# A change to a kernel

A Trainium2 kernel in raw Bass. Each change is traced through the code before it is run; then its result is given, and at the end why.

## The inputs

From the reference program:

~~~python
D_MODEL = 1024
BATCH = 1
SEQ = 1024
DEPTH = 1
D_MIX = D_MODEL
D_PLE = 256
DA = D_MIX // 2
HA = 4
DA_V = DA // HA
DA_QK = DA_V // 2
DB = D_MIX - DA
HB = 16
DB_H = DB // HB
D_IN = 3 * DA + 3 * DB
GRID_W = 64
WIN_R = 8
WIN_C = 16
Q_COLS = 16
K_COLS = 32
ROPE_THETA = 10000.0
EPS = 1e-6
Q_BLOCK = 128
NEG = -1e30
N_GROUPS = 4
EXPERTS_PER_GROUP = 8
N_EXPERTS = N_GROUPS * EXPERTS_PER_GROUP
TOP_K = 2
D_EXPERT = 512
MOE_BLOCK = 128
DEPTH_2 = 2
CHUNK = 64
D_MIX_2 = D_MODEL
D_RET = D_MIX_2 // 2
D_SB = D_MIX_2 - D_RET
RET_HEADS = 4
RET_HEAD_DIM = D_RET // RET_HEADS
SB_HEADS = 8
SB_HEAD_DIM = D_SB // SB_HEADS
ROPE_BASE = 10000.0
ADA_SCALE = 0.2
SPLIT_SIZES = [D_RET] * 4 + [D_SB] * 4
D_IN_2 = sum(SPLIT_SIZES)
_drawn_inputs = setup_inputs
def setup_inputs(seed=0):
    out = dict(first_inputs(seed))
    for name, value in second_inputs(seed + 1).items():
        if name != "x":
            out[name + "_2"] = value
    return out
def setup_inputs(seed=0):
    import zlib
    import numpy as np
    out = dict(_drawn_inputs(seed))
    spreads = {}
    factors = {'g_qa': 2.821,
     'g_ka': 2.707,
     'lam_q1': 2.734,
     'lam_k2': 6.045,
     'g_sub': 3.097,
     'g_qb': 8.0,
     'g_kb': 8.0,
     'rpb': 3.646,
     'g_ffn': 2.7,
     'g_plg': 8.0,
     'g_ple': 6.71,
     'norm_g_2': 8.0,
     'b_ada_2': 4.494,
     'final_g_2': 2.797}
    for name, (base, spread) in spreads.items():
        noise = np.random.default_rng([zlib.crc32(name.encode()), seed]).standard_normal(out[name].shape)
        drawn = base * np.exp(spread * noise) if base else spread * noise
        out[name] = __import__('jax').numpy.asarray(drawn.astype(out[name].dtype))
    for name, factor in factors.items():
        out[name] = (out[name] * factor).astype(out[name].dtype)
    return out
~~~

## The kernel

This version passes the check below. Parts that the changes do not touch are left out, as marked.

~~~python
import concourse.bass as bass
import numpy as np
from concourse import mybir
from contextlib import ExitStack
F = mybir.dt.float32
R = mybir.dt.float32r
BF = mybir.dt.bfloat16
I32 = mybir.dt.int32
ACT = mybir.ActivationFunctionType
ALU = mybir.AluOpType
X = mybir.AxisListType.X
P = 128
SEQ = 1024
DM = 1024
NT = SEQ // P
KT = DM // P
CH = 512
EPS = 1e-6
BIG = 1e30
class Scope:
# ... lines 21 to 27 left out
    def sb(self, name, shape, dt=F):
        return self.stack.enter_context(self.nc.sbuf_tensor(f"{self.tag}_{name}", shape, dt))
# ... lines 30 to 45 left out
def dense_phase(nc, k, tag, src, w, dst, kinds, gain=None, shift=None, rope=None, head=None,
# ... lines 47 to 62 left out
    with ExitStack() as stack:
# ... lines 64 to 71 left out
        psT = [k.ps[:, b:b + 2, :].rearrange("p b n -> p (b n)") for b in (0, 4)]
# ... lines 73 to 82 left out
            junk = s.sb("junk", [P, DM], BF)
# ... lines 84 to 164 left out
        def _(act):
# ... lines 166 to 176 left out
            def take_turned(half):
                if turned is not None:
                    cols = slice(half * CH, (half + 1) * CH)
                    act.copy(xh[:, NK:, cols], turned[:, :, cols]).then_inc(t_hi, 1)
# ... lines 181 to 240 left out
        def _(dve):
# ... lines 242 to 245 left out
            def scale(t, p):
# ... lines 247 to 260 left out
            def take(t, p):
                dve.wait_ge(x_hi, t + 1)
                cols = bass.ds(t * P, P)
                dve.tensor_tensor(xl[:, 0:NK, cols], psT[p][:, 0:NK * P].rearrange("p (k n) -> p k n", k=NK),
                                  xh[:, 0:NK, cols].bitcast(F), ALU.subtract).then_inc(x_lo, 1)
            def take_turned(half):
                if turned is not None:
                    cols = slice(half * CH, (half + 1) * CH)
                    dve.wait_ge(t_hi, half + 1)
                    dve.tensor_tensor(xl[:, NK:, cols], turned[:, :, cols], xh[:, NK:, cols].bitcast(F), ALU.subtract).then_inc(t_lo, 1)
# ... lines 271 to 367 left out
        def _(pe):
            def turn(t):
                p = t % 2
                if norm:
                    pe.wait_ge(x_ready, t + 1)
                else:
                    pe.wait_ge(x_loaded[p], 16 * (t // 2 + 1))
                if t >= 2:
                    pe.wait_ge(x_lo, t - 1)
                for kt in range(NK):
                    last = pe.transpose(psT[p][:, kt * P:(kt + 1) * P], x[p][:, kt * P:(kt + 1) * P], k.ident[:])
                last.then_inc(x_turned, 1)
# ... lines 380 to 407 left out
N_GROUPS, PER_GROUP, TOP_K, D_EXPERT = 4, 8, 2, 512
N_EXPERTS = N_GROUPS * PER_GROUP
# ... lines 410 to 416 left out
def router_phase(nc, k, src, gain, w_rg, w_re, consts, logit_fold, token_ids, p_src, w_ple, g_ple, ple):
# ... lines 418 to 421 left out
    with ExitStack() as stack:
        s = Scope(nc, "rt", stack)
        x = [s.sb(f"x{q}", [P, DM]) for q in range(XB)]
        junk = s.sb("junk", [P, DM], BF)
# ... lines 426 to 451 left out
        blocks, upto, first = (s.sb(n, [P, N_EXPERTS]) for n in ("blocks", "upto", "first"))
# ... lines 453 to 456 left out
        psT = [k.ps[:, b:b + 2, :].rearrange("p b n -> p (b n)") for b in (0, 6)]
# ... lines 458 to 564 left out
        def _(pe):
            def turn(t):
                pe.wait_ge(x_ready, t + 1)
                if t >= 2:
                    pe.wait_ge(x_out, t - 1)
                for kt in range(KT):
                    last = pe.transpose(psT[t % 2][:, kt * P:(kt + 1) * P], x[t % XB][:, kt::KT], k.ident[:])
                last.then_inc(x_turned, 1)
# ... lines 573 to 626 left out
        def _(dve):
# ... lines 628 to 677 left out
            dve.tensor_tensor(gd[:], gl, spread(gmax[:], N_GROUPS), ALU.subtract).then_inc(gd_done, 1)
# ... lines 679 to 688 left out
            dve.tensor_tensor(dtop[:], top[1][:], top[0][:], ALU.subtract).then_inc(dtop_done, 1)
# ... lines 690 to 695 left out
            dve.tensor_tensor(both[:], M[0][:], M[1][:], ALU.add).then_inc(ahead_done, 1)
            dve.wait_ge(cleared, 2)
            for t in range(NT):
                dve.wait_ge(ahead_done, t + 1)
                dve.tensor_tensor(ahead[:, t + 1, :], ahead[:, t, :], both[:, t, :], ALU.add).then_inc(ahead_done, 1)
# ... lines 701 to 708 left out
            for i in range(TOP_K):
                dve.tensor_copy(tok[:, i, :, 2].bitcast(F), slot_w[:, i, :]).then_inc(weights_laid, 1)
# ... lines 711 to 737 left out
def expert_phase(nc, k, w1, w3, w2, h, after):
    HK = KT // 2
    YK = D_EXPERT // P
# ... lines 741 to 743 left out
    HM, YM = D_EXPERT // 4 * 3, DM // 4 * 3
    HQ, YQ = D_EXPERT // 4, DM // 4
    with ExitStack() as stack:
# ... lines 747 to 801 left out
        def _(pool):
            def hand_over(of, to):
                pool.tensor_tensor(to[:, 0:2], of[:, 0:2], nothing[:, 0:2], ALU.add).then_inc(copied, 1)
                pool.wait_ge(copied, 1)
                pool.sem_clear(copied)
            def load_idx(n):
                pool.dma_start(idx[:], k.slot_rows[bass.ds(n * BR, BR), :]).then_inc(idx_loaded, 16)
            def load_row(n):
                pool.dma_start(row[:], k.slot_rows[bass.ds(n * BR, BR), :]).then_inc(row_loaded, 16)
            def gather(n):
# ... lines 812 to 815 left out
                pool.indirect_dma_start(out=xg[:], out_offset=None, in_=k.xn[:, :],
                                        in_offset=bass.IndirectOffsetOnAxis(ap=idx_own[:, 0:1], axis=0)).then_inc(gathered, 16)
            def scatter(n):
# ... lines 819 to 823 left out
                pool.indirect_dma_start(out=h[:, :], out_offset=bass.IndirectOffsetOnAxis(ap=row_own[:, 1:2], axis=0),
                                        in_=y[:], in_offset=None, compute_op=ALU.add).then_inc(stored, 16)
# ... lines 826 to 859 left out
        def _(act):
            def take_x(n):
# ... lines 862 to 864 left out
                act.copy(xT[:].rearrange("p b k n -> p b (k n)"), psX).then_inc(x_taken, 1)
            def gate(n):
                act.wait_ge(h_used, 4 * n + 2)
                if not isinstance(n, int) or n > 0:
                    act.wait_ge(hid_ready, n)
                act.activation(act1[:], psH[0], ACT.Silu).then_inc(silu_done, 1)
            def take_hid(n):
                act.wait_ge(hid_turned, n + 1)
                if not isinstance(n, int) or n > 0:
                    act.wait_ge(y_used, 2 * n)
                act.copy(hT[:].rearrange("p k n -> p (k n)"), psHT).then_inc(hid_taken, 1)
# ... lines 876 to 881 left out
            with act.Fori(1, N2 + 2) as n:
# ... lines 883 to 886 left out
        def _(dve):
            def combine(n):
                dve.wait_ge(silu_done, n + 1)
                dve.wait_ge(h_used, 4 * n + 4)
                if not isinstance(n, int) or n > 0:
                    dve.wait_ge(hid_turned, n)
                for g in range(GROUPS):
                    dve.tensor_tensor(hid[group(g), HM:], psH[1][BR:P, g * HQ:(g + 1) * HQ], act1[BR:P, g * HQ:(g + 1) * HQ], ALU.mult)
                dve.tensor_tensor(hid[:, 0:HM], psH[1][0:BR, :], act1[0:BR, :], ALU.mult).then_inc(hid_ready, 1)
            def take_y(n):
                dve.wait_ge(y_used, 2 * n + 2)
                if not isinstance(n, int) or n > 0:
# ... lines 899 to 904 left out
                dve.tensor_scalar(y[:], y[:], row[:, 2:3].bitcast(F), None, ALU.mult).then_inc(y_out, 1)
            N2 = blocks_less_2(dve)
            combine(0)
            with dve.Fori(1, N2 + 2) as n:
                combine(n)
# ... lines 910 to 912 left out
        def _(pe):
            def turn_x(n):
                pe.wait_ge(gathered, 16 * (n + 1))
                if not isinstance(n, int) or n > 0:
                    pe.wait_ge(x_taken, n)
                for kt in range(KT):
                    last = pe.transpose(psX[:, kt // HK, kt % HK * BR:(kt % HK + 1) * BR], xg[:].rearrange("p (n k) -> p k n", k=KT)[:, kt, :],
                                        k.ident[0:BR, 0:BR])
                last.then_inc(x_turned, 1)
            def up(n):
                pe.wait_ge(x_taken, n + 1)
                if not isinstance(n, int) or n > 0:
                    pe.wait_ge(hid_ready, n)
                for j in range(4):
                    pe.wait_ge(h_loaded[j], 16 * (n + 1))
                    o = psH[j // 2]
                    for q in range(HK):
                        kt = (j % 2) * HK + q
                        first, end = kt == 0, kt == KT - 1
                        tokens = [xT[:, kt // HK, kt % HK, group(g)] for g in range(GROUPS)]
                        for g in range(GROUPS):
                            pe.matmul(o[group(g), :], tokens[g], wh[j][:, q, 0:HM], start=first, stop=end)
                        for g in range(GROUPS):
                            last = pe.matmul(o[BR:P, g * HQ:(g + 1) * HQ], tokens[g], wh[j][:, q, HM:], start=first and g == 0, stop=end,
                                             skip_group_check=True)
                    last.then_inc(h_used, 1)
            def turn_hid(n):
                pe.wait_ge(hid_ready, n + 1)
                if not isinstance(n, int) or n > 0:
                    pe.wait_ge(hid_taken, n)
                for q in range(YK):
                    last = pe.transpose(psHT[:, q * BR:(q + 1) * BR], hid[:].rearrange("p (n k) -> p k n", k=YK)[:, q, :], k.ident[0:BR, 0:BR])
                last.then_inc(hid_turned, 1)
            def down(n):
                pe.wait_ge(hid_taken, n + 1)
                if not isinstance(n, int) or n > 0:
                    pe.wait_ge(y_out, n)
                for j in range(2):
                    pe.wait_ge(y_loaded[j], 16 * (n + 1))
                    for i in range(HY):
                        q = j * HY + i
                        first, end = q == 0, q == YK - 1
                        for half in range(2):
                            cols = slice(0, CH) if half == 0 else slice(CH, YM)
                            for g in range(GROUPS):
                                pe.matmul(psY[group(g), cols], hT[:, q, group(g)], wy[j][:, i, cols], start=first, stop=end)
                            for g in ((0, 1), (2,))[half]:
                                last = pe.matmul(psY[BR:P, g * YQ:(g + 1) * YQ], hT[:, q, group(g)], wy[j][:, i, YM:], start=first and g != 1,
# ... lines 961 to 963 left out
            turn_x(0)
            up(0)
            turn_x(1)
            turn_hid(0)
            with pe.Fori(1, N2 + 2) as n:
                up(n)
                turn_x(n + 1)
                down(n - 1)
                turn_hid(n)
            down(N2 + 1)
HA, DQK, DV = 4, 64, 128
LAM_INIT = 0.8 - 0.6
def diff_attention_phase(nc, k, proj, dst, lams, g_sub, rpb, c, w_ada, b_ada, norm_g, mod):
    TILES = HA * NT
# ... lines 978 to 985 stand in the diff
        o_all = s.sb("o_all", [P, NT, HA * DV])
        junk = s.sb("junk", [P, DV])
        neg_max = [s.sb(f"neg_max{c}", [P, 1]) for c in range(2)]
        total = [[s.sb(f"total{c}_{b}", [P, 1]) for b in range(2)] for c in range(2)]
        inv, inv_1 = [s.sb(f"inv{b}", [P, 1]) for b in range(2)], s.sb("inv_1", [P, 1])
        coef = s.sb("coef", [P, 1])
        sq, ms, sd, rs = (s.sb(n, [P, TILES]) for n in ("sq", "ms", "sd", "rs"))
        lam_b = [s.sb(f"lam{i}", [P, DQK]) for i in range(4)]
        dots, edots, neg_lam = s.sb("dots", [P, 2]), s.sb("edots", [P, 2]), s.sb("neg_lam", [P, 1])
        prod = [s.sb(f"prod{i}", [P, DQK]) for i in range(2)]
        gs = s.sb("gs", [P, DV])
        psS = [k.ps[:, 2 * c:2 * c + 2, :].rearrange("p b n -> p (b n)") for c in range(2)]
        psT = [k.ps[:, 4 + i, :] for i in range(2)]
        psO = k.ps[:, 6, 0:DV]
        consts_loaded, loaded = s.sem("consts_loaded"), s.sems("loaded", 3)
        turned, taken, lowered = s.sem("turned"), s.sem("taken"), s.sem("lowered")
        scored, maxed, exped, inverted = (s.sems(n, 2) for n in ("scored", "maxed", "exped", "inverted"))
        coef_done, w_ready, w_turned, wT_ready, pv_done, o_out, sq_done = (s.sem(n) for n in (
            "coef_done", "w_ready", "w_turned", "wT_ready", "pv_done", "o_out", "sq_done"))
# ... lines 1005 to 1007 left out
        bias = s.sb("bias", [P, PAIRS, OFFS, GRID])
        rpb_sb = s.sb("rpb", [HB, OFFS * (2 * WIN_C - 1)])
        WB, GROUPS = 4, 4
        GP, SPAN = P // GROUPS, 3 * DM * LAYERS // HA
        QN = SPAN // GROUPS
        wb = [s.sb(f"w_ada{i}", [P, SPAN]) for i in range(WB)]
        c_raw, c_act = s.sb("c_raw", [P, KT]), s.sb("c_act", [P, KT, GP])
        m_bias, m_row, m_norm, m_gained = (s.sb(n, [P, HA, QN]) for n in ("m_bias", "m_row", "m_norm", "m_gained"))
        psM = k.ps[:, 7, 0:QN]
        c_loaded, c_done, ada_loaded, ada_used = s.sem("c_loaded"), s.sem("c_done"), s.sems("ada_loaded", WB), s.sem("ada_used")
        ada_consts_loaded, mod_stored = s.pool_sem("ada_consts_loaded"), s.pool_sem("mod_stored")
        norm_cleared, row_taken, row_done, one_added, gain_done = (s.sem(n) for n in (
            "norm_cleared", "row_taken", "row_done", "one_added", "gain_done"))
        def mod_pieces(first, n):
            done = 0
            while done < n:
                at = first + done
                width = min(QN - at % QN, n - done)
                yield done, width, at // SPAN, at % SPAN // QN, at % QN
                done += width
        block = s.block()
        @block.sync
        def _(sp):
            def load_ada(i):
                h, kt = i // KT, i % KT
                half = slice(h % 2 * SPAN, (h % 2 + 1) * SPAN)
                sp.dma_start(wb[i % WB][:], w_ada[h // 2].rearrange("(p k) n -> p k n", p=P)[:, kt, half]).then_inc(ada_loaded[i % WB], 16)
            sp.dma_start(c_raw[:], c.rearrange("(p k) -> p k", p=P)).then_inc(c_loaded, 16)
            for to, row in list(zip(lam_b, lams)):
# ... lines 1037 to 1043 stand in the diff
            for i in range(WB):
                load_ada(i)
            for h in range(1, HA):
                first = [i * HA * DV + h * DV for i in range(3)]
                sp.wait_ge(turned, 4 * h)
                load(0, first)
                load(1, first)
# ... lines 1051 to 1057 stand in the diff
                load_ada(i)
            for t in range(NT):
                sp.wait_ge(final, HA * (t + 1))
                sp.dma_start(dst[t * P:(t + 1) * P, 0:HA * DV], o_all[:, t, :]).then_inc(stored, 16)
            sp.wait_ge(stored, 16 * NT)
        @block.gpsimd
        def _(pool):
            lay_bias(pool, k, bias, rpb_sb, rpb, cleared, bias_laid)
            pool.memset(m_norm[:], 0.0).then_inc(norm_cleared, 1)
            pool.wait_ge(norm_cleared, 1)
            for g in range(GROUPS):
                part = slice(g * GP, (g + 1) * GP)
                pool.dma_start(m_bias[part, :, :], b_ada.rearrange("l (o f g n) -> o (l f) g n", o=1, f=2, g=GROUPS)[:, :, g, :].to_broadcast([GP, HA, QN])
                               ).then_inc(ada_consts_loaded, 16)
            pieces = list(mod_pieces(DM, DM))
# ... lines 1073 to 1077 left out
            for h in range(HA):
                pool.wait_ge(row_taken, h + 1)
                pool.tensor_tensor(m_row[:, h, :], m_row[:, h, :], m_bias[:, h, :], ALU.add).then_inc(row_done, 1)
                pool.wait_ge(row_done, h + 1)
                pool.tensor_scalar(m_gained[:, h, :], m_row[:, h, :], 1.0, None, ALU.add).then_inc(one_added, 1)
                pool.wait_ge(one_added, h + 1)
                pool.tensor_tensor(m_gained[:, h, :], m_gained[:, h, :], m_norm[:, h, :], ALU.mult).then_inc(gain_done, 1)
                pool.wait_ge(gain_done, h + 1)
                for to, of in ((0, m_row), (1, m_gained), (2, m_row)):
                    for done, n, f, g, at in mod_pieces(to * DM, DM):
                        if f == h % 2:
                            pool.dma_start(mod[h // 2, to:to + 1, done:done + n], of[g * GP:g * GP + 1, h, at:at + n]).then_inc(mod_stored, 16)
                            stores += 1
            pool.wait_ge(mod_stored, 16 * stores)
        @block.tensor
# ... lines 1093 to 1160 stand in the diff
                act.wait_ge(pv_done, i + 1)
                act.wait_ge(inverted[0], i + 1)
                act.activation(o_all[:, t, bass.ds(h * DV, DV)], psO, ACT.Copy, scale=inv[t % 2][:]).then_inc(o_out, 1)
            act.preload_act_table(ACT.Silu)
            act.wait_ge(c_loaded, 16)
            act.activation(c_act[:], c_raw[:].rearrange("p (k o) -> p k o", o=1).to_broadcast([P, KT, GP]), ACT.Silu).then_inc(c_done, 1)
# ... lines 1167 to 1190 stand in the diff
        @block.vector
        def _(dve):
            n = [0]
            def link(ins):
                n[0] += 1
                ins.then_inc(did, 1)
                dve.wait_ge(did, n[0])
            dve.wait_ge(consts_loaded, 16 * 5)
            for i in range(2):
                link(dve.tensor_tensor(prod[i][:], lam_b[2 * i][:], lam_b[2 * i + 1][:], ALU.mult))
                dve.tensor_reduce(dots[:, i:i + 1], prod[i][:], X, ALU.add).then_inc(dots_done, 1)
            link(dve.tensor_scalar(gs[:], gs[:], 1.0 - LAM_INIT, None, ALU.mult))
            dve.wait_ge(edots_done, 1)
            link(dve.tensor_tensor(neg_lam[:], edots[:, 1:2], edots[:, 0:1], ALU.subtract))
            link(dve.tensor_scalar(neg_lam[:], neg_lam[:], -LAM_INIT, None, ALU.add))
# ... lines 1206 to 1218 stand in the diff
                dve.scalar_tensor_tensor(out=coef[:], in0=inv_1[:], scalar=total[0][t % 2][:], in1=neg_lam[:],
                                         op0=ALU.mult, op1=ALU.mult).then_inc(coef_done, 1)
                dve.wait_ge(coef_done, i + 1)
# ... lines 1222 to 1257 stand in the diff
            link(dve.reciprocal(rs[:], sd[:]))
            for t in range(NT):
                for h in range(HA):
                    o = o_all[:, t, h * DV:(h + 1) * DV]
                    i = NT * h + t
                    dve.scalar_tensor_tensor(out=o, in0=o, scalar=rs[:, i:i + 1], in1=gs[:],
                                             op0=ALU.mult, op1=ALU.mult).then_inc(final, 1)
HB, DB_H, GRID, ROWS, WIN_R, WIN_C = 16, 32, 64, 16, 8, 16
OFFS = 2 * WIN_R - 1
PAIRS = HB // 2
QUADS = HB // 4
def lay_bias(pool, k, bias, rpb_sb, rpb, cleared, laid):
    pool.memset(bias[:], BIG).then_inc(cleared, 1)
    pool.dma_start(rpb_sb[:], rpb.rearrange("h r w -> h (r w)")).then_inc(laid, 16)
    pool.wait_ge(laid, 16)
# ... lines 1273 to 1276 left out
    pool.dma_start(k.bias_rows, bias[:]).then_inc(laid, 16)
    pool.wait_ge(laid, 48)
    src = k.neg_rpb.rearrange("(p h) r w -> h p r w", h=2)
    def one(c, first, off):
        for h in range(2):
            pool.dma_start(k.bias_rows[bass.ds(c + h * GRID, 1), :, :, bass.ds(first, WIN_C)],
                           src[h:h + 1, :, :, bass.ds(off, WIN_C)]).then_inc(laid, 16)
    half = WIN_C // 2
    last = GRID - WIN_C
    with pool.Fori(0, half) as c:
        one(c, 0, WIN_C - 1 - c)
    with pool.Fori(half, last + half) as c:
        one(c, c - half, half - 1)
    with pool.Fori(last + half, GRID) as c:
        one(c, last, last - c + WIN_C - 1)
    pool.wait_ge(laid, 16 * (2 * GRID + 3))
def neighbourhood_phase(nc, k, proj, consts, after):
    Q0, K0, V0 = 3 * 512, 4 * 512, 5 * 512
    QC = 4 * DB_H
    with ExitStack() as stack:
        s = Scope(nc, "na", stack)
        bias = s.sb("bias", [P, 2, OFFS, GRID])
# ... lines 1299 to 1301 left out
        q_hi, q_lo = (s.sb(n, [P, ROWS, 4, GRID], R) for n in ("q_hi", "q_lo"))
        k_hi, k_lo = s.sb("k_hi", [P, SEQ], R), s.sb("k_lo", [P, SEQ], R)
# ... lines 1304 to 1308 left out
        neg_max = [[s.sb(f"neg_max{a}{b}", [P, 1]) for b in range(2)] for a in range(2)]
        total = [s.sb(f"total{a}", [P, 2]) for a in range(2)]
# ... lines 1311 to 1314 left out
        psS = [[k.ps[:, 2 * a + b, :] for b in range(2)] for a in range(2)]
        psT = [k.ps[:, 4 + b, :] for b in range(2)]
        psO, psR = ([k.ps[:, 6 + a, i * GRID:(i + 1) * GRID] for a in range(2)] for i in range(2))
        consts_loaded, loaded = s.sem("consts_loaded"), s.sems("loaded", 4)
        spared, lowered = s.sem("spared"), s.sem("lowered")
        cleared, turned, taken, bias_loaded = (s.sem(n) for n in ("cleared", "turned", "taken", "bias_loaded"))
        scored, biased, exped, e_turned, eT_ready = (s.sem(n) for n in ("scored", "biased", "exped", "e_turned", "eT_ready"))
# ... lines 1322 to 1327 left out
        def _(sp):
            sp.dma_start(own[:], consts[:, 0:QC]).then_inc(consts_loaded, 16)
            sp.dma_start(fold[:], consts[:, QC:QC + GRID]).then_inc(consts_loaded, 16)
            def load_qk(first):
                for i in range(2):
                    sp.dma_start(raw[i][:], proj[:, bass.ds(first[i], QC)].rearrange("(t p) d -> p t d", p=P)).then_inc(loaded[i], 16)
            def load_bias(pair):
                sp.dma_start(bias[:], k.bias_rows[:, bass.ds(pair, 2), :, :]).then_inc(bias_loaded, 16)
            def load_v(first):
                sp.dma_start(v_even[:], proj[:, bass.ds(first[2], QC)].rearrange("(t p) d -> p t d", p=P)).then_inc(loaded[2], 16)
                sp.dma_start(v_odd[:], proj[GRID:SEQ - GRID, bass.ds(first[2], QC)].rearrange("(t p) d -> p t d", p=P)
                             ).then_inc(loaded[3], 16)
# ... lines 1340 to 1343 left out
            with sp.Fori(1, QUADS) as q:
                first = [sp.snap(c0 + q * QC) for c0 in (Q0, K0, V0)]
                pair = sp.snap(2 * q)
                sp.wait_ge(turned, 4 * q)
                load_qk(first)
# ... lines 1349 to 1351 left out
                load_v(first)
        @block.gpsimd
        def _(pool):
            pool.memset(q_hi[:].bitcast(F), 0.0).then_inc(cleared, 1)
        @block.tensor
        def _(pe):
            def score(g, r):
                a = r % 2
                if r >= 2:
                    pe.wait_ge(biased, 2 * (g - 1))
                else:
                    pe.wait_ge(biased, 2 * (g - r))
                for i_pass, (qq, kk) in enumerate(((q_hi, k_hi), (q_lo, k_hi), (q_hi, k_lo))):
                    for b in range(2):
                        two = slice(b * 2 * DB_H, (b + 1) * 2 * DB_H)
                        last = pe.matmul(psS[a][b], qq[two, r, 2 * b:2 * b + 2, :].rearrange("p h c -> p (h c)"),
                                         kk[two, first_row(r) * GRID:first_row(r) * GRID + CH],
                                         start=(i_pass == 0), stop=(i_pass == 2))
                last.then_inc(scored, 1)
            pe.wait_ge(consts_loaded, 32)
            with pe.Fori(0, QUADS) as q:
                for i in range(2):
                    pe.wait_ge(loaded[i], 16 * (q + 1))
                    for b in range(2):
                        pe.wait_ge(eT_ready, 2 * ROWS * q)
                        pe.wait_ge(lowered, 4 * q + 2 * i)
                        for n in range(4):
                            last = pe.transpose(psT[b][:, n * P:(n + 1) * P], raw[i][:, 4 * b + n, :], k.ident[:])
                        last.then_inc(turned, 1)
                pe.wait_ge(lowered, 4 * q + 4)
                pe.wait_ge(loaded[2], 16 * (q + 1))
                pe.wait_ge(loaded[3], 16 * (q + 1))
# ... lines 1384 to 1386 left out
                for r in range(ROWS):
                    g, a = g0 + r, r % 2
                    for b in range(2):
                        pe.wait_ge(exped, 2 * g + b + 1)
# ... lines 1391 to 1410 left out
        def _(act):
            act.preload_act_table(ACT.Exp)
            with act.Fori(0, QUADS) as q:
                g0 = act.snap(ROWS * q)
                for b in range(2):
                    act.wait_ge(turned, 4 * q + b + 1)
# ... lines 1417 to 1422 left out
                    last.then_inc(taken, 1)
                for b in range(2):
                    act.wait_ge(turned, 4 * q + b + 3)
                    act.copy(k_hi[:, b * CH:(b + 1) * CH], psT[b]).then_inc(taken, 1)
                def exps(g, a, before):
                    act.wait_ge(inverted, before)
                    for b in range(2):
                        act.wait_ge(biased, 2 * g + b + 1)
                        act.activation(e[a][b][:], sc[a][b][:], ACT.Exp, scale=-1.0, bias=neg_max[a][b][:],
                                       accum_out=total[a][:, b:b + 1]).then_inc(exped, 1)
                def take(g):
                    act.wait_ge(e_turned, 2 * g + 1)
                    act.wait_ge(multiplied, g)
                    act.copy(eT[0][:], psT[0]).then_inc(eT_ready, 1)
                def factor(g, r, a):
                    act.wait_ge(multiplied, g + 1)
                    act.wait_ge(row_out, g - 1 if r >= 2 else g - r)
                    act.copy(inv_T[a][:], psR[a]).then_inc(factor_out, 1)
# ... lines 1441 to 1450 left out
        def _(dve):
            def add_bias(g, a, off):
                for b in range(2):
                    nb = bias[:, b, off:off + WIN_R, :].rearrange("p r c -> p (r c)")
                    dve.tensor_tensor_reduce(sc[a][b][:], psS[a][b], nb, 1.0, BIG, ALU.add, ALU.min,
                                             neg_max[a][b][:]).then_inc(biased, 1)
            def take(g):
                dve.wait_ge(e_turned, 2 * g + 2)
                dve.wait_ge(eT_ready, 2 * g + 1)
                dve.tensor_copy(eT[1][:], psT[1]).then_inc(eT_ready, 1)
            def spread_of(g, r, a):
                dve.wait_ge(exped, 2 * g + 2)
                dve.reciprocal(inv[a][:], total[a][:]).then_inc(inverted, 1)
# ... lines 1464 to 1474 left out
            dve.memset(q_lo[:].bitcast(F), 0.0).then_inc(cleared, 1)
            dve.wait_ge(consts_loaded, 32)
            with dve.Fori(0, QUADS) as q:
                g0 = dve.snap(ROWS * q)
                for b in range(2):
                    dve.wait_ge(taken, 4 * q + b + 1)
# ... lines 1481 to 1485 left out
                    last.then_inc(lowered, 1)
                for b in range(2):
                    dve.wait_ge(taken, 4 * q + b + 3)
                    cols = slice(b * CH, (b + 1) * CH)
                    dve.tensor_tensor(k_lo[:, cols], psT[b], k_hi[:, cols].bitcast(F), ALU.subtract).then_inc(lowered, 1)
# ... lines 1491 to 1513 left out
HR, DR = 4, 128
def retention_phase(nc, k, tag, proj, dst, decay, q_decay, k_decay, tile_decay):
    RET = HR * DR
    with ExitStack() as stack:
# ... lines 1518 to 1528 left out
        psT = [k.ps[:, i, :] for i in range(2)]
        psKV = k.ps[:, 4:6, :].rearrange("p b n -> p (b n)")
        psX = [k.ps[:, b:b + 2, :].rearrange("p b n -> p (b n)") for b in (2, 6)]
        loaded = [s.sems(f"loaded{p}", 2) for p in range(2)]
        v_loaded, g_loaded, consts_loaded, stored = (s.sem(n) for n in ("v_loaded", "g_loaded", "consts_loaded", "stored"))
        turned, taken, kd_done, scored, kv_done, qd_done, sm_done, state_done, product = (s.sem(n) for n in (
# ... lines 1535 to 1544 left out
        def _(sp):
            def load(h):
                for i in range(2):
                    first = h * DR + i * RET
                    sp.dma_start(raw[h % 2][i][:], part(proj[:, first:first + DR])).then_inc(loaded[h % 2][i], 16)
# ... lines 1550 to 1554 left out
            sp.dma_start(v[:], part(proj[:, 2 * RET:3 * RET])).then_inc(v_loaded, 16)
            load(1)
            sp.dma_start(g[:], part(proj[:, 3 * RET:4 * RET])).then_inc(g_loaded, 16)
# ... lines 1558 to 1565 left out
        def _(pe):
            def turn(h):
                for i in range(2):
                    pe.wait_ge(loaded[h % 2][i], 16 * (h // 2 + 1))
                    for b in range(2):
                        if 4 * h + 2 * i + b >= 2:
                            pe.wait_ge(taken, 4 * h + 2 * i + b - 1)
                        for n in range(4):
                            last = pe.transpose(psT[b][:, n * P:(n + 1) * P], raw[h % 2][i][:, 4 * b + n, :], k.ident[:])
                        last.then_inc(turned, 1)
            def score(h):
                p, ch = h % 2, slice(h * DR, (h + 1) * DR)
                pe.wait_ge(taken, 4 * h + 4)
                if h >= 2:
                    pe.wait_ge(normed, h - 1)
                for t in range(NT):
                    last = pe.matmul(psX[p][:, tile(t)], kT[p][:, tile(t)], qT[p][:, tile(t)], start=True, stop=True)
                    if t % 4 == 3:
                        last.then_inc(scored, 1)
                if h == 0:
                    pe.wait_ge(v_loaded, 16)
                pe.wait_ge(kd_done, h + 1)
                if h >= 1:
                    pe.wait_ge(state_done, (NT - 1) * h)
                for t in range(NT - 1):
                    pe.matmul(psKV[:, tile(t)], kd[p][:, tile(t)], v[:, t, ch], start=True, stop=True).then_inc(kv_done, 1)
# ... lines 1592 to 1614 left out
        def _(act):
# ... lines 1616 to 1626 left out
            def normalise(u, h, a, b):
# ... lines 1628 to 1633 left out
                for t in range(a, b):
                    last = act.activation(nrm[p][:, tile(t)], psX[p][:, tile(t)], ACT.Identity, scale=rs[p][:, t:t + 1],
                                          bias=shift[p][:, t:t + 1])
# ... lines 1637 to 1646 left out
        def _(dve):
            def decayed(h):
# ... lines 1649 to 1657 left out
                for b in range(2):
                    cols = slice(b * CH, (b + 1) * CH)
# ... lines 1660 to 1707 left out
HS, DS = 8, 64
Z_TOP = 40.0
def stick_breaking_phase(nc, k, tag, proj, dst, consts, after):
    S0, SB, Y0 = 4 * HR * DR, HS * DS, HR * DR
    UNITS = [(pair, half, s) for pair in range(HS // 2) for half in (1, 0) for s in range(4 * half + 3, -1, -1)]
    N = len(UNITS)
    PER = N // (HS // 2)
    with ExitStack() as stack:
# ... lines 1716 to 1718 left out
        q_hi, q_lo, k_hi, k_lo = ([s_.sb(f"{n}{p}", [P, SEQ], R) for p in range(2)] for n in ("q_hi", "q_lo", "k_hi", "k_lo"))
# ... lines 1720 to 1727 left out
        psT = k.ps[:, 4:6, :]
        psO = k.ps[:, 6, :]
        psM = k.ps[:, 7, :]
        loaded, v_loaded, g_loaded, con_loaded, stored = s_.sems("loaded", 2), s_.sem("v_loaded"), s_.sem("g_loaded"), s_.sem("con_loaded"), s_.sem("stored")
        con_done, turned, taken, lowered, scored, copied, capped, exped, logged, softed = (s_.sem(n) for n in (
# ... lines 1733 to 1740 left out
        def cols(n):
            return slice(off(n), CH)
        def first(n):
# ... lines 1744 to 1773 left out
        def _(sp):
# ... lines 1775 to 1786 left out
            for i in range(HS):
                pair, half = i // 2, 1 - i % 2
# ... lines 1789 to 1796 left out
        def _(pe):
            def turn(pair, group, bank):
                i, b = (1 - group // 2), 1 - group % 2
                pe.wait_ge(loaded[i], 16 * (pair + 1))
                for t in range(4):
                    end = pe.transpose(bank[:, t * P:(t + 1) * P], raw[i][:, 4 * b + t, :], k.ident[:])
                end.then_inc(turned, 1)
            def score(n):
                pair, half, s = UNITS[n]
                p = pair % 2
                pe.wait_ge(lowered, 4 * (pair + 1))
                if n >= 2:
                    pe.wait_ge(copied, n - 1)
                qs, ks = slice(CH * half + off(n), CH * (half + 1)), slice(s * P, (s + 1) * P)
                diagonal = s >= 4 * half
                for i, (kk, qq) in enumerate(((k_hi, q_hi), (k_lo, q_hi), (k_hi, q_lo))):
                    for a in range(2):
                        head = slice(a * DS, (a + 1) * DS)
                        end = pe.matmul(psZ[n % 2][:, a, cols(n)], kk[p][head, ks], qq[p][head, qs],
                                        start=(i == 0), stop=(i == 2 and not diagonal))
                if diagonal:
                    for a in range(2):
                        end = pe.matmul(psZ[n % 2][:, a, off(n):off(n) + P], ident_r[:], mask_r[:], start=False, stop=True)
                end.then_inc(scored, 1)
# ... lines 1821 to 1841 left out
            def multiply(n):
                pair, half, s = UNITS[n]
# ... lines 1844 to 1880 left out
        def _(act):
            def take(pair, group, bank):
                to, b = (k_hi, q_hi)[group // 2][pair % 2], 1 - group % 2
# ... lines 1884 to 1886 left out
                act.activation(to[:, b * CH:(b + 1) * CH], bank, ACT.Copy,
                               scale=1.0 if group < 2 else DS ** -0.5).then_inc(taken, 1)
# ... lines 1889 to 1944 left out
        def _(dve):
            def lower(pair, group, bank):
# ... lines 1947 to 1950 left out
                to, of = ((k_lo, k_hi), (q_lo, q_hi))[group // 2]
                half = slice(b * CH, (b + 1) * CH)
# ... lines 1953 to 1978 left out
            def rows(i):
                pair, half = i // 2, 1 - i % 2
# ... lines 1981 to 2004 left out
def norm_phase(nc, k, src, gain, dst):
    with ExitStack() as stack:
# ... lines 2007 to 2009 left out
        gain_b, junk = s.sb("gain", [P, DM]), s.sb("junk", [P, DM], BF)
        ss, ms, sd, rs = (s.sb(n, [P, NT]) for n in ("ss", "ms", "sd", "rs"))
        loaded, gain_loaded = s.sems("loaded", NT), s.sem("gain_loaded")
# ... lines 2013 to 2046 left out
def build(nc, a, out):
    with ExitStack() as stack:
        k = Shared()
        k.ps = stack.enter_context(nc.psum_tensor("ps", [P, 8, CH], F))
        k.early, k.early_loads = stack.enter_context(nc.sbuf_tensor("early", [P, KT, CH], F)), 0
        k.early_loaded = stack.enter_context(nc.semaphore("early_loaded"))
        k.ident = stack.enter_context(nc.sbuf_tensor("ident", [P, P], F))
# ... lines 2054 to 2062 left out
        proj, att, h3, h4, h5 = (scratch(n, [SEQ, w]) for n, w in (
            ("proj", 6 * CH), ("att", DM), ("h3", DM), ("h4", DM), ("h5", DM)))
# ... lines 2065 to 2078 left out
        diff_attention_phase(nc, k, proj, att, [a[n][0] for n in ("lam_q1", "lam_k1", "lam_q2", "lam_k2")],
                             a["g_sub"][0], a["rpb"][0], a["c_2"][0], a["w_ada_2"], a["b_ada_2"], a["norm_g_2"], mod)
# ... lines 2081 to 2114 left out
    half, logit = np.arange(P)[:, None] % (P // 2), np.arange(N_GROUPS + N_EXPERTS)[None, :]
# ... lines 2116 to 2142 left out
~~~

## The check

Each version is built for the chip and then run in the instruction-level simulator with its race detector on. The run must end, and the outputs must be finite and agree with the reference within bounds. A version can fail by a data race, a semaphore race, a deadlock, NaN or inf, wrong values, a read of memory that it has not written, or a refusal by the build. The simulator fills memory that was never written with NaN and refuses most reads of bytes that still belong to an earlier tile. The race detector takes semaphore waits and drains, with what follows from them, as order. Queue order serves between TensorE's matmuls and transposes, except in the row-tile case below; on another engine it does not order a compute instruction's write after an earlier compute instruction's read, whatever the distance. It also counts as data races, when nothing orders them, two engines on one PSUM bank and 32-partition quadrant, reads included; two matmuls from different row tiles of one tiling mode into one bank and quadrant; and two Pool instructions in which different Q7 cores both read or both write the same 16 partitions, the cores being counted from each operand's start partition. A wait on an engine's compute instruction covers its earlier compute instructions. Most reads of SBUF or PSUM bytes last written under another tensor's name are refused, padding included.

## Change 1, to the kernel above

~~~diff
--- before.py
+++ after.py
@@ -978,8 +978,9 @@
     with ExitStack() as stack:
         s = Scope(nc, "da", stack)
         qk_raw = [s.sb(f"raw{i}", [P, NT, DV]) for i in range(2)]
-        v = s.sb("v", [P, NT, DV])
-        q_hi, q_lo, k_hi, k_lo = (s.sb(n, [P, SEQ], R) for n in ("q_hi", "q_lo", "k_hi", "k_lo"))
+        v = [s.sb(f"v{b}", [P, NT, DV]) for b in range(2)]
+        q_hi, q_lo, k_hi, k_lo = ([s.sb(f"{n}{b}", [P, SEQ], R) for b in range(2)] for n in ("q_hi", "q_lo", "k_hi", "k_lo"))
+        TURN_AT = 2
         e = [[s.sb(f"e{c}_{b}", [P, SEQ]) for b in range(2)] for c in range(2)]
         w = s.sb("w", [P, SEQ])
         wT = s.sb("wT", [P, SEQ])
@@ -1037,7 +1038,7 @@
                 sp.dma_start(to[:], row_to_all(row, DQK)).then_inc(consts_loaded, 16)
             sp.dma_start(gs[:], row_to_all(g_sub, DV)).then_inc(consts_loaded, 16)
             def load(i, first):
-                sp.dma_start((qk_raw[0], qk_raw[1], v)[i][:], proj[:, bass.ds(first[i], DV)].rearrange("(t p) d -> p t d", p=P)
+                sp.dma_start((qk_raw[0], qk_raw[1], v[first[i] // DV % HA % 2])[i][:], proj[:, bass.ds(first[i], DV)].rearrange("(t p) d -> p t d", p=P)
                              ).then_inc(loaded[i], 16)
             for i in range(3):
                 load(i, [c * HA * DV for c in range(3)])
@@ -1051,7 +1052,8 @@
                 for i in range(KT * (h - 1) + WB, KT * h + WB):
                     sp.wait_ge(ada_used, i - WB + 1)
                     load_ada(i)
-                sp.wait_ge(pv_done, NT * h)
+                if h > 1:
+                    sp.wait_ge(pv_done, NT * (h - 1))
                 load(2, first)
             for i in range(KT * (HA - 1) + WB, KT * HA):
                 sp.wait_ge(ada_used, i - WB + 1)
@@ -1093,68 +1095,81 @@
         def _(pe):
             def modulate(h, kt):
                 pe.wait_ge(ada_loaded[kt % WB], 16 * (KT // WB * h + kt // WB + 1))
-                if kt == 0:
+                if kt == 0 and h > 0:
                     pe.wait_ge(row_taken, h)
                 for g in range(GROUPS):
                     last = pe.matmul(psM[g * GP:(g + 1) * GP, :], c_act[:, kt, :], wb[kt % WB][:, g * QN:(g + 1) * QN],
                                      start=(kt == 0), stop=(kt == KT - 1))
                 last.then_inc(ada_used, 1)
-            def score(i, t):
-                if not isinstance(i, int) or i > 0:
+            def score(i):
+                h, t = divmod(i, NT)
+                if i > 0:
                     pe.wait_ge(exped[0], i)
                     pe.wait_ge(exped[1], i)
+                if t == 0:
+                    pe.wait_ge(lowered, 4 * (h + 1))
                 for n in range(2):
                     for i_pass, (q, kk) in enumerate(((q_hi, k_hi), (q_lo, k_hi), (q_hi, k_lo))):
                         for c in range(2):
                             half = slice(c * DQK, (c + 1) * DQK)
-                            last = pe.matmul(psS[c][:, n * CH:(n + 1) * CH], q[half, t * P:(t + 1) * P],
-                                             kk[half, n * CH:(n + 1) * CH], start=(i_pass == 0), stop=(i_pass == 2))
+                            last = pe.matmul(psS[c][:, n * CH:(n + 1) * CH], q[h % 2][half, t * P:(t + 1) * P],
+                                             kk[h % 2][half, n * CH:(n + 1) * CH], start=(i_pass == 0), stop=(i_pass == 2))
                             if n == 1 and i_pass == 2:
                                 last.then_inc(scored[c], 1)
             pe.wait_ge(c_done, 1)
-            with pe.Fori(0, HA) as h:
-                for i in range(2):
-                    pe.wait_ge(loaded[i], 16 * (h + 1))
-                    for b in range(2):
-                        pe.wait_ge(wT_ready, 2 * NT * h)
-                        pe.wait_ge(lowered, 4 * h + 2 * i)
-                        for q in range(4):
-                            last = pe.transpose(psT[b][:, q * P:(q + 1) * P], qk_raw[i][:, 4 * b + q, :], k.ident[:])
-                        last.then_inc(turned, 1)
-                pe.wait_ge(lowered, 4 * h + 4)
-                pe.wait_ge(loaded[2], 16 * (h + 1))
-                score(NT * h, 0)
-                score(NT * h + 1, 1)
-                for t in range(NT):
-                    i = NT * h + t
+            def turn(h, g):
+                i, b = divmod(g, 2)
+                pe.wait_ge(loaded[i], 16 * (h + 1))
+                if g > 1 and h == 0:
+                    pe.wait_ge(lowered, g - 1)
+                for q in range(4):
+                    last = pe.transpose(psT[b][:, q * P:(q + 1) * P], qk_raw[i][:, 4 * b + q, :], k.ident[:])
+                last.then_inc(turned, 1)
+            for g in range(4):
+                turn(0, g)
+            score(0)
+            score(1)
+            for i in range(TILES):
+                h, t = divmod(i, NT)
+                if t > 0:
                     modulate(h, t)
-                    if t + 2 < NT:
-                        score(i + 2, t + 2)
-                    pe.wait_ge(w_ready, i + 1)
-                    for b in range(2):
-                        for q in range(4):
-                            kt = 4 * b + q
-                            last = pe.transpose(psT[b][:, q * P:(q + 1) * P], w[:, kt * P:(kt + 1) * P], k.ident[:])
-                        last.then_inc(w_turned, 1)
+                if i + 2 < TILES:
+                    score(i + 2)
+                if t == 0:
+                    modulate(h, t)
+                g = t - TURN_AT
+                if h + 1 < HA and 0 < g <= 4:
+                    pe.wait_ge(lowered, 4 * (h + 1) + g)
+                pe.wait_ge(w_ready, i + 1)
+                for b in range(2):
+                    for q in range(4):
+                        kt = 4 * b + q
+                        last = pe.transpose(psT[b][:, q * P:(q + 1) * P], w[:, kt * P:(kt + 1) * P], k.ident[:])
+                    last.then_inc(w_turned, 1)
+                if i > 0:
                     pe.wait_ge(o_out, i)
-                    for b in range(2):
-                        pe.wait_ge(wT_ready, 2 * i + b + 1)
-                        for q in range(4):
-                            kt = 4 * b + q
-                            last = pe.matmul(psO, wT[:, kt * P:(kt + 1) * P], v[:, kt, :], start=(kt == 0), stop=(kt == NT - 1))
-                    last.then_inc(pv_done, 1)
+                if t == 0:
+                    pe.wait_ge(loaded[2], 16 * (h + 1))
+                for b in range(2):
+                    pe.wait_ge(wT_ready, 2 * i + b + 1)
+                    for q in range(4):
+                        kt = 4 * b + q
+                        last = pe.matmul(psO, wT[:, kt * P:(kt + 1) * P], v[h % 2][:, kt, :], start=(kt == 0), stop=(kt == NT - 1))
+                last.then_inc(pv_done, 1)
+                if h + 1 < HA and 0 <= g < 4:
+                    turn(h + 1, g)
         @block.scalar
         def _(act):
-            def exps(i, t, c):
+            def exps(i, c):
                 act.wait_ge(maxed[c], i + 1)
-                if t > 0:
+                if i > 1:
                     act.wait_ge(w_ready, i - 1)
-                act.activation(e[c][t % 2][:], psS[c], ACT.Exp, bias=neg_max[c][:],
-                               accum_out=total[c][t % 2][:]).then_inc(exped[c], 1)
+                act.activation(e[c][i % 2][:], psS[c], ACT.Exp, bias=neg_max[c][:],
+                               accum_out=total[c][i % 2][:]).then_inc(exped[c], 1)
             def take_turned(i):
                 for b in range(2):
                     act.wait_ge(w_turned, 2 * i + b + 1)
-                    if b == 0 and (not isinstance(i, int) or i > 0):
+                    if b == 0 and i > 0:
                         act.wait_ge(pv_done, i)
                     act.copy(wT[:, b * CH:(b + 1) * CH], psT[b]).then_inc(wT_ready, 1)
             def take_rows(i, h, t):
@@ -1167,24 +1182,28 @@
             act.preload_act_table(ACT.Exp)
             act.wait_ge(dots_done, 2)
             act.activation(edots[:], dots[:], ACT.Exp).then_inc(edots_done, 1)
-            with act.Fori(0, HA) as h:
-                for g in range(4):
-                    act.wait_ge(turned, 4 * h + g + 1)
-                    to = (q_hi, k_hi)[g // 2][:, (g % 2) * CH:(g % 2 + 1) * CH]
-                    act.activation(to, psT[g % 2], ACT.Copy, scale=DQK ** -0.5 if g < 2 else 1.0).then_inc(taken, 1)
-                i0 = act.snap(NT * h)
-                act.wait_ge(w_ready, i0)
-                for t in range(2):
+            def take_high(h, g):
+                act.wait_ge(turned, 4 * h + g + 1)
+                to = (q_hi, k_hi)[g // 2][h % 2][:, (g % 2) * CH:(g % 2 + 1) * CH]
+                act.activation(to, psT[g % 2], ACT.Copy, scale=DQK ** -0.5 if g < 2 else 1.0).then_inc(taken, 1)
+            for g in range(4):
+                take_high(0, g)
+            for i in range(2):
+                for c in range(2):
+                    exps(i, c)
+            for i in range(TILES):
+                h, t = divmod(i, NT)
+                take_turned(i)
+                if i + 2 < TILES:
                     for c in range(2):
-                        exps(i0 + t, t, c)
-                for t in range(NT):
-                    take_turned(i0 + t)
-                    if t + 2 < NT:
-                        for c in range(2):
-                            exps(i0 + t + 2, t + 2, c)
-                    take_rows(i0 + t, h, t)
-                act.wait_ge(ada_used, KT * (h + 1))
-                act.copy(m_row[:, bass.ds(h, 1), :].rearrange("p o n -> p (o n)"), psM).then_inc(row_taken, 1)
+                        exps(i + 2, c)
+                take_rows(i, h, t)
+                g = t - TURN_AT
+                if h + 1 < HA and 0 <= g < 4:
+                    take_high(h + 1, g)
+                if t == NT - 1:
+                    act.wait_ge(ada_used, KT * (h + 1))
+                    act.copy(m_row[:, h, :], psM).then_inc(row_taken, 1)
             act.preload_act_table(ACT.Sqrt)
             act.wait_ge(ms_done, 1)
             act.activation(sd[:], ms[:], ACT.Sqrt).then_inc(sd_done, 1)
@@ -1206,13 +1225,13 @@
             def maxima(i):
                 for c in range(2):
                     dve.wait_ge(scored[c], i + 1)
-                    if not isinstance(i, int) or i > 0:
+                    if i > 0:
                         dve.wait_ge(exped[c], i)
                     dve.tensor_reduce(neg_max[c][:], psS[c], X, ALU.max, negate=True).then_inc(maxed[c], 1)
             def combine(i, t):
                 dve.wait_ge(exped[1], i + 1)
                 dve.wait_ge(exped[0], i + 1)
-                if not isinstance(i, int) or i > 0:
+                if i > 0:
                     dve.wait_ge(w_turned, 2 * i)
                 dve.reciprocal(inv_1[:], total[1][t % 2][:]).then_inc(inverted[1], 1)
                 dve.wait_ge(inverted[1], i + 1)
@@ -1222,36 +1241,40 @@
                 dve.scalar_tensor_tensor(out=w[:], in0=e[1][t % 2][:], scalar=coef[:], in1=e[0][t % 2][:],
                                          op0=ALU.mult, op1=ALU.add).then_inc(w_ready, 1)
             def invert(i, t):
-                if t > 0:
+                if i > 1:
                     dve.wait_ge(o_out, i - 1)
                 dve.reciprocal(inv[t % 2][:], total[0][t % 2][:]).then_inc(inverted[0], 1)
             def squares(i, h, t):
                 dve.wait_ge(o_out, i + 1)
-                dve.wait_ge(sq_done, i)
+                if i > 0:
+                    dve.wait_ge(sq_done, i)
                 o = o_all[:, t, bass.ds(h * DV, DV)]
                 dve.tensor_tensor(junk[:], o, o, ALU.mult).then_inc(squared, 1)
                 dve.wait_ge(squared, i + 1)
-                dve.tensor_reduce(sq[:, bass.ds(i, 1)], junk[:], X, ALU.add).then_inc(sq_done, 1)
-            with dve.Fori(0, HA) as h:
-                i0 = dve.snap(NT * h)
-                for g in range(4):
-                    dve.wait_ge(taken, 4 * h + g + 1)
-                    cols = slice((g % 2) * CH, (g % 2 + 1) * CH)
-                    dve.scalar_tensor_tensor(out=(q_lo, k_lo)[g // 2][:, cols], in0=psT[g % 2],
-                                             scalar=DQK ** -0.5 if g < 2 else 1.0,
-                                             in1=(q_hi, k_hi)[g // 2][:, cols].bitcast(F),
-                                             op0=ALU.mult, op1=ALU.subtract).then_inc(lowered, 1)
-                dve.wait_ge(o_out, i0)
-                maxima(i0)
-                for t in range(NT):
-                    if t + 1 < NT:
-                        maxima(i0 + t + 1)
-                    combine(i0 + t, t)
-                    invert(i0 + t, t)
-                    if t >= 2:
-                        squares(i0 + t - 2, h, t - 2)
-                for t in range(NT - 2, NT):
-                    squares(i0 + t, h, t)
+                dve.tensor_reduce(sq[:, i:i + 1], junk[:], X, ALU.add).then_inc(sq_done, 1)
+            def take_low(h, g):
+                dve.wait_ge(taken, 4 * h + g + 1)
+                cols = slice((g % 2) * CH, (g % 2 + 1) * CH)
+                dve.scalar_tensor_tensor(out=(q_lo, k_lo)[g // 2][h % 2][:, cols], in0=psT[g % 2],
+                                         scalar=DQK ** -0.5 if g < 2 else 1.0,
+                                         in1=(q_hi, k_hi)[g // 2][h % 2][:, cols].bitcast(F),
+                                         op0=ALU.mult, op1=ALU.subtract).then_inc(lowered, 1)
+            for g in range(4):
+                take_low(0, g)
+            maxima(0)
+            for i in range(TILES):
+                h, t = divmod(i, NT)
+                if i + 1 < TILES:
+                    maxima(i + 1)
+                combine(i, t)
+                invert(i, t)
+                if i >= 2:
+                    squares(i - 2, (i - 2) // NT, (i - 2) % NT)
+                g = t - TURN_AT
+                if h + 1 < HA and 0 <= g < 4:
+                    take_low(h + 1, g)
+            for i in range(TILES - 2, TILES):
+                squares(i, i // NT, i % NT)
             dve.wait_ge(sq_done, TILES)
             dve.tensor_scalar(ms[:], sq[:], 1.0 / DV, EPS, ALU.mult, ALU.add).then_inc(ms_done, 1)
             dve.wait_ge(sd_done, 1)
~~~

### Trace

1. The diff, in order.
- Allocations: `v` becomes two tiles, `q_hi, q_lo, k_hi, k_lo` become pairs, and `TURN_AT = 2` is new.
- Sync: `load` picks `v[first[i] // DV % HA % 2]`. The wait before `load(2, first)` becomes `pv_done >= NT * (h - 1)`, for `h > 1` only.
- TensorE: the `Fori` is unrolled over `TILES` = 32. `turn(h + 1, g)` writes psT banks 4 and 5 at t = 2..5, and `score(i)` crosses heads. The `lowered` waits move, and `modulate(h, 0)` comes after `score`.
- ScalarE: `exps` keys buffers by `i % 2`. `take_high(h + 1, g)` runs at the end of trips t = 2..5. The `m_row` copy is at t = 7.
- VectorE: maxima cross heads, `take_low(h + 1, g)` ends trips t = 2..5, and `squares` lags by two throughout.

2. Space. The growth is 4 KiB (`v`) plus 4 × 4 KiB, so 20 KiB per partition. The printed large tiles are raw 8, v 8, q/k 32, e 16, w and wT 8, o_all 16, bias 30, wb 24, the four m_ tiles 24, and early 16 KiB, which is 182 KiB. Small tiles add a few more. The Trainium skill's SBUF page gives about 208 KiB usable. Some allocations are left out, so no full total can be formed, but the printed ones leave room.

3. The `v` index. For i = 2, `first[2]` = 2·512 + 128h. Divided by 128 this is 8 + h; `% 4` gives h and `% 2` gives the parity. Head 0 goes to v[0] and head 1 to v[1]. TensorE reads `v[h % 2]`, after `loaded[2] >= 16 * (h + 1)` at t = 0.
Can head 2's load overwrite head 0's v[0] early? Its wait is `pv_done >= 8`, the count after head 0's last product. Head 1 fills a fresh tile. Both are ordered.

4. Prologue on TensorE. `turn(0, 0)` and `turn(0, 1)` fill banks 4 and 5. `turn(0, 2)` waits `lowered >= 1` and `turn(0, 3)` waits `lowered >= 2`, so each bank has been read by ScalarE (through `taken`) and by VectorE before reuse. `score(0)` waits `lowered >= 4`, which covers the first w transposes too.
ScalarE runs `take_high(0, 0..3)` and VectorE `take_low(0, 0..3)`; afterwards `taken` is 4 and `lowered` is 4. Nothing circles here: VectorE's `maxima(0)` follows, `scored` reaches 1, and `exps(0)` runs on `maxed >= 1`.

5. psT reuse in the middle. At i = 2, TensorE waits `wT_ready >= 5` and `>= 6`, so both banks have been copied out before `turn(1, 0)` writes bank 4. At i = 3, g = 1 gives `lowered >= 5` before the w transposes, matching `take_low(1, 0)`, the fifth increment. At t = 6, g = 4 gives `lowered >= 8`. The bank handover is covered as far as TensorE goes. It does require `take_low(1, 0)` to finish before trip 3's transposes.

6. What do ScalarE and VectorE need of each other in a prefetch trip? ScalarE's trip i, in its own order, is:
`take_turned(i)`; `exps(i + 2, c)`; `take_rows(i, h, t)`; then `take_high(h + 1, g)`.
`exps(i + 2, c)` begins with `act.wait_ge(maxed[c], i + 1)` on its own argument, so it needs `maxed >= i + 3`.
VectorE's trip i is `maxima(i + 1)`, `combine(i, t)`, `invert(i, t)`, `squares(i - 2, ...)`, then `take_low(h + 1, g)`.
`maxed` is incremented once per c by each `maxima`: `maxima(0)` gives 1, and trip j's `maxima(j + 1)` gives j + 2.

7. Trips by hand. i = 0: ScalarE wants `maxed >= 3` for `exps(2)`. VectorE reaches 2 in trip 0 and 3 at the start of trip 1. Trip 0 on VectorE has no `take_low` (g = −2), so VectorE goes on. i = 1: `exps(3)` wants 4, which VectorE gives at the start of trip 2 by `maxima(3)`. Trip 1 has g = −1, so no prefetch.
i = 2: g = 0, h + 1 = 1 < 4. ScalarE's `exps(4)` wants `maxed >= 5`, which only `maxima(4)` at the start of VectorE's trip 3 can give. VectorE's trip 2 ends with `take_low(1, 0)`, whose first line is `dve.wait_ge(taken, 4 * h + g + 1)`, that is `taken >= 5`. After the prologue `taken` is 4, and the fifth increment is `take_high(1, 0)`, which ScalarE issues after `exps(4)` and `take_rows(2)`.

8. Is there another way out of that circle? `taken` is incremented, in the printed phase, only in `take_high`, and `maxed` only in `maxima`. Both waits stand on their engines' own in-order streams; the Trainium skill states the ScalarE and VectorE queues are strict FIFO, so `maxima(4)` cannot overtake the waiting `take_low(1, 0)` and `take_high(1, 0)` cannot overtake `exps(4)`. The cycle is: VectorE waits for `taken` 5, ScalarE for `maxed[0]` 5, and `maxed[0]` 5 comes after VectorE's wait. It does not depend on timing. The lines left out concern other phases and helpers, not these calls.

9. Was the lag harmless without the prefetch? VectorE's trip i otherwise waits at most on `exped` i + 1 (ScalarE trip i − 2), `w_turned` 2i, and `o_out` i − 1 (ScalarE trip i − 2). All of these are behind it, so VectorE can run one trip ahead as `exps(i + 2)` demands. The new wait asks for the end of ScalarE's trip i itself, which is two trips further on and breaks that lead.

10. Remaining places. `exps` writes `e[c][i % 2]` after `w_ready >= i - 1`, so `combine(i - 2)` has read it. `invert` waits `o_out >= i - 1` before rewriting `inv`. `modulate(h, 0)` waits `row_taken >= h`, and the copy at t = 7 waits `ada_used >= 8(h + 1)`, while TensorE issues `modulate(h, 7)` in the same trip. q/k pairs alternate, so head 1's writes miss head 0's reads. No earlier failure appears.

11. Weighing. The circle at i = 2 between `take_low(1, 0)` and `exps(4)` exists on every schedule and is met in head 0. No race or refusal was found before it. The forecast is that the kernel stops with ScalarE and VectorE waiting on each other.

Verdict before the run: it deadlocks (chance of passing: 3 in 100).

### Result

The version deadlocked.

~~~text
DeadlockException: Deadlock detected!
simulate(): machine quiescent with 9 timeline(s) still parked — deadlock:
  Core 0: ACT waits for DVE, DVE waits for ACT.
  The program has branches, so an instruction said to be still to come may never run.
  Core 0: ACT is stuck at I-3557 (EventSemaphore, just before kernel.py:1167): da_maxed0 (Sem113) is 4 and must be >= 5. DVE I-4075 (TensorReduce, kernel.py:1230) would add 1, but comes 2 instructions after I-4072, where DVE is stuck; 27 more instructions would add to it.
  Core 0: DVE is stuck at I-4072 (TensorScalarPtr, kernel.py:1258): da_taken (Sem109) is 4 and must be >= 5. ACT I-3566 (Activation, kernel.py:1188) would add 1, but comes 6 instructions after I-3557, where ACT is stuck; 11 more instructions would add to it.
  Core 0: PE is stuck at I-2327 (EventSemaphore, just before kernel.py:1115): da_exped0 (Sem115) is 4 and must be >= 5. ACT I-3558 (Activation, kernel.py:1167) would add 1, but comes 1 instruction after I-3557, where ACT is stuck; 27 more instructions would add to it.
  Core 0: SP is stuck at I-1911 (DMACopy, kernel.py:1035): da_ada_used (Sem142) is 4 and must be >= 5. PE I-2370 (Matmult, kernel.py:1101) would add 1, but comes 38 instructions after I-2327, where PE is stuck; 27 more instructions would add to it.
  Core 0: PL is stuck at I-2099 (TensorTensor, kernel.py:1082)
~~~

## Trying a fix

Step 7 found it: DVE, stuck with da_taken at 4, needs `take_high(1, 0)`; ACT, with da_maxed0 at 4, needs `maxima(4)`, queued behind DVE's `take_low(1, 0)`. Each `take_low` must follow the next trip's maxima yet precede that trip's w transposes; placing it between `maxima` and `combine` does both.

~~~diff
--- before.py
+++ after.py
@@ -1267,11 +1267,11 @@
                 if i + 1 < TILES:
                     maxima(i + 1)
+                g = t - TURN_AT - 1
+                if h + 1 < HA and 0 <= g < 4:
+                    take_low(h + 1, g)
                 combine(i, t)
                 invert(i, t)
                 if i >= 2:
                     squares(i - 2, (i - 2) // NT, (i - 2) % NT)
-                g = t - TURN_AT
-                if h + 1 < HA and 0 <= g < 4:
-                    take_low(h + 1, g)
             for i in range(TILES - 2, TILES):
                 squares(i, i // NT, i % NT)
~~~

In trip 3 `maxima(4)` now raises `maxed` to 5 before `take_low(1, 0)` waits, so ScalarE passes `exps(4)` and reaches `take_high(1, 0)`. TensorE's trip 3 wait for `lowered` 5 still precedes its w transposes. The last piece lands in trip 6, where `score(8)` wants `lowered` 8; `maxima(7)` needs only `score(7)` from trip 5. The counts hold and no space is added. A race hidden behind the deadlock remains the main risk. Chance of passing: 88 in 100.

The patched version passed the check.

The run confirms that the deadlock is gone and that the outputs agree; the version was not run on a chip. The patch cures the fault and keeps the change. The order in which `take_low(1, 0)` stands before `combine(3)` is the same in both versions; what differs is that `maxima(4)` now stands before `take_low(1, 0)`. "must follow the next trip's maxima" holds only while `take_high` stays behind `exps`. "needs only `score(7)`" is false: `maxima(7)` also waits `exped[c]` >= 7.

## Why change 1 failed

An instruction behind a wait on an in-order queue cannot satisfy that wait. The order rests on the Trainium skill's FIFO statement for ScalarE and VectorE. A chip would hang too, since the waits are the program's own. Before the change, the handover stood at the head's start, before that head's `maxima` and `exps`, so the lead that `exps` asks of VectorE inside a head was not needed there.

The trace in hindsight. The forecast before the first run was right, by the right cause. Steps 6 and 7 decided it.

Step 8 is false in "The lines left out concern other phases and helpers": some stand in this phase, before `bias = s.sb(` and after `pieces = list(`. The cycle needs none of them. Step 9 is false in "waits at most on": `maxima(i + 1)` also waits `scored[c]` >= i + 2, and there are waits on VectorE's own semaphores such as `coef_done`. Its conclusion holds.

The passing run of the patched version supports, in the simulator, the closings of steps 3 to 5 and 10, for the lines that both versions share, and it settles the space doubt of step 2.

To carry over. When a prefetch handover is added to software-pipelined engine loops, write out the in-order streams of the engines from its first trip on. Check that the new wait does not need an increment that stands, on another engine, behind a wait for something that this engine issues only after the new wait, directly or through further engines.
